# A change to a kernel

A Trainium2 kernel in raw Bass. Each change is traced through the code before it is run; then its result is given, and at the end why.

## The inputs

From the reference program:

~~~python
D_MODEL = 1024
BATCH = 1
SEQ = 512
DEPTH = 1
GRID_W = 64
CTX_LEN = 256
RET_HEADS = 4
RET_DK = 128
RET_DV = 128
RET_CHUNK = 128
WIN_HEADS = 8
WIN_KV_HEADS = 2
WIN_HEAD_DIM = 64
WINDOW = 128
WIN_BLOCK = 128
NA_HEADS = 8
NA_HEAD_DIM = 64
NA_ROWS_MAX = 8
NA_COLS = 16
N_EXPERTS = 16
EXPERT_HIDDEN = 1024
CAPACITY_FACTOR = 2
N_BRANCHES = 3
N_MOD = 6
ROPE_BASE = 10000.0
EPS = 1e-6
NEG_INF = -1e30
RET_QK = RET_HEADS * RET_DK
RET_V = RET_HEADS * RET_DV
WIN_Q = WIN_HEADS * WIN_HEAD_DIM
WIN_KV = WIN_KV_HEADS * WIN_HEAD_DIM
NA_W = NA_HEADS * NA_HEAD_DIM
IN_SPLITS = (('q_r', RET_QK), ('k_r', RET_QK), ('v_r', RET_V), ('g_r', RET_V),
             ('q_w', WIN_Q), ('k_w', WIN_KV), ('v_w', WIN_KV),
             ('q_n', NA_W), ('k_n', NA_W), ('v_n', NA_W),
             ('gates', N_BRANCHES * D_MODEL))
IN_COLS = 2 * RET_QK + 2 * RET_V + WIN_Q + 2 * WIN_KV + 3 * NA_W + N_BRANCHES * D_MODEL
KV_NAMES = ('k_r', 'v_r', 'k_w', 'v_w', 'k_n', 'v_n')
def setup_inputs(seed=0):
    out = dict(first_inputs(seed))
    for name, value in second_inputs(seed + 1).items():
        if name != "x":
            out[name + "_2"] = value
    return out
def setup_inputs(seed=0):
    import zlib
    import numpy as np
    out = dict(_drawn_inputs(seed))
    spreads = {}
    factors = {'b_mod': 2.985,
     'g_mix': 7.649,
     'g_ffn': 7.759,
     'ret_gn': 8.0,
     'win_sink': 8.0,
     'na_rpb': 8.0,
     'mla_q_norm_2': 8.0,
     'mla_kv_norm_2': 6.026,
     'gla_af_b_2': 5.416,
     'gla_ab_b_2': 5.725,
     'pool_scale_2': 4.481,
     'gla_af_w2_2': 3.973,
     'gla_ab_w2_2': 3.941,
     'gla_norm_2': 4.794}
    for name, (base, spread) in spreads.items():
        noise = np.random.default_rng([zlib.crc32(name.encode()), seed]).standard_normal(out[name].shape)
        drawn = base * np.exp(spread * noise) if base else spread * noise
        out[name] = jnp.asarray(drawn.astype(out[name].dtype))
    for name, factor in factors.items():
        out[name] = (out[name] * factor).astype(out[name].dtype)
    return out
~~~

## The kernel

This version passes the check below. Parts that the changes do not touch are left out, as marked.

~~~python
import concourse.bass as bass
from concourse import mybir
from contextlib import ExitStack
import numpy as np
P = 128
D = 1024
KT = D // P
CTX, SEQ = 256, 512
TOK = CTX + SEQ
TT = TOK // P
EPS = 1e-6
NE, CAP, FF = 16, 64, 1024
# ... lines 13 to 18 left out
ALL = ((0, 384), (384, 384))
# ... lines 20 to 23 left out
B2 = dict(q=0, kv=256, kr=384, mgate=416, px=928, pgate=1440, gq=1952, gk=2208, gv=2464, af=2976,
          ab=2992, ggate=3008, merge=3520)
LAYERS = (0, 1)
# ... lines 27 to 31 left out
def stream_plan():
    def cols(w, lead, name, c0, n):
        return [((name, t), w, lead, None, np.arange(c0 + t * P, c0 + t * P + P)) for t in range(n)]
    def rhs(w, lead, name, c0, n, per=2):
# ... lines 36 to 49 stand in the diff
            for g in (f, f + 1):
                c0 = B1["gates"] + b * D + g * P
# ... lines 52 to 65 stand in the diff
        small[0:16] = B2["af"] + np.arange(16)
        small[32:48] = B2["ab"] + np.arange(16)
# ... lines 68 to 74 stand in the diff
        ukv = np.arange(8)[:, None] * 128 + np.arange(64)[None, :]
# ... lines 76 to 89 left out
def is_split(name):
    if name[0] == "branch" and len(name) == 4 and name[1:3] == WHOLE_BRANCH:
        return False
    return (name[0] if isinstance(name[0], str) else name[0][0]) in SPLIT
def padded_tiles(n):
    per = NSLOT * (UNIT // 1024)
    return -(-n // per) * per
PARAMS = (("bmod", 96), ("gmix", 16), ("gffn", 8), ("gfinal", 8), ("cond", 16), ("cond2", 16),
          ("retgn", 4), ("sink", 8), ("decay", 8)) + tuple(
# ... lines 99 to 131 left out
    flip = np.zeros((P, P), f)
# ... lines 133 to 142 left out
    row, col = (t // 64).astype(f), (t % 64).astype(f)
# ... lines 144 to 172 left out
def program(nc, dram, scratch, out):
# ... lines 174 to 177 left out
    plan = [p[0] for p in stream_plan()]
    rounds = padded_tiles(len(plan)) // (NSLOT * 2)
    with ExitStack() as ctx:
        def sbuf(name, cols):
            return ctx.enter_context(nc.sbuf_tensor(name, [P, cols], f32))
        with nc.sbuf_tensor("residual", [P, KT * TOK], f32) as R, nc.sbuf_tensor("hidden", [P, KT * TOK], f32) as H:
            R3, H3 = (a[:, :].rearrange("p (k t) -> p k t", k=KT) for a in (R, H))
# ... lines 185 to 187 left out
        parts = ctx.enter_context(nc.sbuf_tensor("weight_parts", [P, 4096], f32r))[:, :]
        parts = parts.rearrange("p (s x n) -> p s x n", s=2, x=2)
        split_tiles = [n for n, name in enumerate(plan) if is_split(name)]
        split_reader = []
        par = sbuf("params_sb", NPAR)
        con = sbuf("consts_sb", NCONST)
        with nc.sbuf_tensor("arena", [P, ARENA], f32) as arena:
            pass
        arena_parts = ctx.enter_context(nc.sbuf_tensor("arena_parts", [P, ARENA], f32r))
        small = sbuf("small", 520)
        psum = ctx.enter_context(nc.psum_tensor("psum", [P, 8 * 512], f32))
# ... lines 199 to 205 left out
        psum_full = sem("psum_full")
        group_no = {}
        def cols(*name):
            g = group_no[name]
            return psum[:, (g % 3) * 1024:(g % 3) * 1024 + 1024]
        def C(name, n=None):
            a, b = CCOL[name]
            return con[:, a:b]
        def Pm(name):
            a, b = PCOL[name]
            return par[:, a:b]
        def area(at, n):
            assert at + n <= ARENA, (at, n, ARENA)
            return arena[:, at:at + n]
        def split(ap, **kw):
            (k, v), = kw.items()
            return ap.rearrange(f"p ({k} n) -> p {k} n", **kw)
# ... lines 223 to 232 left out
        modA = split(small[:, 0:96], a=48)
        gmA = split(small[:, 96:112], a=KT)
# ... lines 235 to 241 stand in the diff
        sums = small[:, 248:264]
        esink = small[:, 264:280]
# ... lines 244 to 265 left out
            def next(self, name, n=1):
                self.seen[name] = self.seen.get(name, 0) + n
                return sem(name), self.at(self.seen[name], name)
# ... lines 269 to 271 left out
            def sig(self, name, n=1):
                self.made[name] = self.made.get(name, 0) + n
                self.last = (sem(name), self.made[name], name)
                return sem(name), n
            def read(self, *name):
                g = group_no[name]
                self.last = (psum_free[g % 3], g // 3 + 1, "slot")
                return psum_free[g % 3], 1
            def own(self):
                s, v, key = self.last
                return s, self.at(v, key)
            def written(self, *name):
                return psum_full, self.at(group_no[name] + 1, "groups")
            def taken(self, *name):
                g = group_no[name]
                return psum_free[g % 3], self.at(g // 3 + 1, "slot")
# ... lines 288 to 300 left out
        RET = 6144
# ... lines 302 to 313 left out
        WIN = 6144
# ... lines 315 to 320 left out
        NA = 6144
        nQ, nK = split(area(NA, 2048), a=4), split(area(NA + 2048, 3072), a=4)
        nV = split(area(NA + 5120, 3072), a=TT)
        AT2 = NA + 8192
# ... lines 325 to 327 left out
        MRG = 9216
# ... lines 329 to 354 left out
            return (3 * f + 2 * b + g - f) % 4
# ... lines 356 to 362 stand in the diff
            return (split(area(at, 2 * TOK), a=2), split(area(at + 2 * TOK, 2 * TOK), a=2),
# ... lines 364 to 397 left out
        M = 6144
# ... lines 399 to 425 left out
        def _(pe):
            E = Eng(pe, "pe")
            state = dict(g=0, tile=0, owed=0, ended=0, token=0)
            def group(*name):
                g = state["g"]
                group_no[name] = g
                state["g"] += 1
                if g >= 3:
                    pe.wait_ge(psum_free[g % 3], E.at(g // 3, "slot"))
                return psum[:, (g % 3) * 1024:(g % 3) * 1024 + 1024]
            def mm(o, lhsT, rhs, start, stop):
                return nc.tensor.matmul(o, lhsT, rhs, start=start, stop=stop)
            def flip(o, a):
                return nc.tensor.transpose(o, a, C("ident")[0:a.shape[0], 0:a.shape[0]])
            def refill(ins):
                if state["owed"]:
                    ins.then_inc(sem("weights_used"), state["owed"])
                    state["owed"] = 0
            def weights(*name):
                n = state["tile"]
                assert plan[n] == name, (plan[n], name)
                state["tile"] += 1
                if n % 2 == 0:
                    u = n // 2
                    pe.wait_ge(loaded[u % NSLOT], E.at(16 * (u // NSLOT + 1), "ring"))
                at = (n // 2 % NSLOT) * UNIT + (n % 2) * 1024
                return ring[:, at:at + 1024]
            def done(n=1):
                for _ in range(n):
                    state["ended"] += 1
                    if state["ended"] % 2 == 0:
                        state["owed"] += 1
# ... lines 458 to 489 left out
            def project_tokens(tiles, name):
                ps = [group(*name, p) for p in range(TT // 2)]
                for i, tile in enumerate(tiles):
# ... lines 493 to 507 left out
                        split_reader.append((sem("token_tile_used"), state["token"]))
# ... lines 509 to 535 stand in the diff
                ps = group("stat", name)
                for i, src in enumerate(srcs):
# ... lines 538 to 600 left out
            def branch_product(key, b, g, hi, lo):
                ps = group("branch", key, b, g)
                for t in range(4):
                    y_hi, y_lo = branch_high(key, b, t), branch_low(key, b, t)
                    half = (384,) * 2 if y_hi.shape[1] == TOK else (512,)
# ... lines 606 to 632 left out
            def w_out(key, tiles, chunks):
                for f in range(KT):
# ... lines 635 to 641 stand in the diff
            for t in range(4):
                project_tile(("k_r", t), ("k_r", t), ALL)
# ... lines 644 to 663 left out
            def ret_values(h):
                ps = group("rY", h)
                for pr in range(3):
                    pe.wait_ge(*E.taken("rS", h, pr))
                    n = 3 * h + pr
                    for i in range(2):
                        kt = 2 * pr + i
                        ins = mm(ps[:, 0:SEQ], rV[:, kt, h * P:(h + 1) * P], rP[:, n % 4, i * 512:(i + 1) * 512],
                                 kt == 0, kt == TT - 1)
# ... lines 673 to 684 stand in the diff
# ... lines 685 to 702 left out
# ... lines 703 to 712 stand in the diff
# ... lines 713 to 724 left out
# ... lines 725 to 730 stand in the diff
            for p in range(TT // 2):
# ... lines 732 to 737 stand in the diff
# ... lines 738 to 757 left out
            for tt in range(4):
                for k in range(KT):
# ... lines 760 to 770 stand in the diff
                ins = nc.tensor.transpose(ps[:, tt * NE:(tt + 1) * NE], eC[0:NE, tt * P:(tt + 1) * P],
                                          C("ident")[0:NE, 0:NE])
# ... lines 773 to 852 left out
            assert state["owed"] == 1 and state["tile"] % 2 == 0, state
# ... lines 854 to 873 left out
# ... lines 874 to 882 stand in the diff
                for t in range(2):
                    project_tile((("gk", l), t), ("gk", l, t), ALL)
                project_tokens([(("gv", l), i) for i in range(4)], ("gv", l))
                project_tile(("small", l), ("small", l), ALL)
                w2 = weights("decay_w2", l)
                pe.wait_ge(*E.taken("small", l))
                for d in range(2):
                    for t in range(2):
                        ps = group("decay", l, d, t)
                        for ci, (c0, n) in enumerate(ALL):
                            ins = mm(ps[:, ci * 512:ci * 512 + n], w2[32 * d:32 * d + 16, t * P:(t + 1) * P],
                                     gSM[32 * d:32 * d + 16, c0:c0 + n], True, True)
# ... lines 895 to 901 stand in the diff
                        ps = group("KT", l, d, cp)
                        for i in range(2):
                            for t in range(2):
                                c = 2 * cp + i
# ... lines 906 to 911 stand in the diff
# ... lines 912 to 924 left out
                for c in OWN_CHUNKS[l]:
                    QI, QS, KS, QZ = gChunk(c % 2)
# ... lines 927 to 950 left out
                project_tile((("ggate", l), 0), ("ggate", l, 0), own)
# ... lines 952 to 955 left out
                    project_tile((("ggate", l), t), ("ggate", l, t), own)
# ... lines 957 to 1021 left out
        def _(act):
            E = Eng(act, "act")
            act_ = nc.scalar.activation
            def square(src, k, view):
                if k >= 4:
                    act.wait_ge(*E.next("squares_added"))
                dst = nSq[:, (k - 1) % 3, :] if k else nRs
                act_(view(dst), view(src[:, k, :]), ACT.Square).then_inc(*E.sig("squares_ready"))
                if k == KT - 1:
                    E.seen["squares_added"] += 3
            def squares(src, view=lambda a: a, before=None):
                for k in range(KT):
                    if before:
                        before(k)
                    square(src, k, view)
# ... lines 1037 to 1041 left out
            def pick_tokens(c0, n):
                return lambda a: a[:, c0:c0 + n]
            def pick_heads(t0, t1):
                return lambda a: split(a, h=4)[:, :, t0:t1]
            def high():
                i = E.made.get("high_written", 0)
                n = split_tiles[i]
                act.wait_ge(loaded[n // 2 % NSLOT], 16 * (n // 2 // NSLOT + 1))
                if i >= 2:
# ... lines 1051 to 1056 stand in the diff
                for p in range(TT // 2):
                    evac((*name, p), dst[:, 2 * p:2 * p + 2, :].rearrange("p a n -> p (a n)"), n=1024)
            def shift_in(mod, col, chunks, parted=True):
                for k in range(KT):
                    act.wait_ge(*E.next("scaled_ready"))
                    if chunks is ALL:
                        act_(H3[:, k, 0:CTX], H3[:, k, 0:CTX], ACT.Identity, bias=mod[:, col + k, 1:2])
                    ins = act_(H3[:, k, CTX:TOK], H3[:, k, CTX:TOK], ACT.Identity, bias=mod[:, col + k, 0:1])
                    if not parted:
                        ins.then_inc(*E.sig("ffn_hidden_ready"))
                        continue
                    ins.then_inc(*E.sig("act_step"))
                    act.wait_ge(*E.own())
                    act_(Hhi[:, k, :], H3[:, k, :], ACT.Copy).then_inc(*E.sig("hidden_high"))
            def evac(name, dst, chunks=None, n=None, func=ACT.Copy, rows=(0, P), ahead=False, **kw):
# ... lines 1072 to 1075 left out
                src = ps[:, 0:n] if chunks is None else bank_view(ps, chunks)
                act_(dst, src, func, **kw).then_inc(*E.read(*name))
            def attention(name, pw, sink=False, before=None):
                pP, pT, _ = pw
                us = units(ATT[name])
                base = unit_base[name]
                def exps(i):
                    t, hh, qi = us[i]
                    L, _ = spans(name, qi)
# ... lines 1085 to 1109 left out
            def gates(key, chunks):
# ... lines 1111 to 1129 left out
                for k in range(KT):
                    act_(mHi[:, k, v], mMG[:, k, v], ACT.Copy).then_inc(*E.sig("merged_high"))
            act.wait_ge(*E.next("params_loaded", 16))
            act_(cond.rearrange("p a b -> p (a b)"), Pm("cond"), ACT.Silu).then_inc(*E.sig("cond_ready"))
            act_(cond2.rearrange("p a b -> p (a b)"), Pm("cond2"), ACT.Silu).then_inc(*E.sig("cond2_ready"))
            act_(lt1, Pm("decay"), ACT.Abs).then_inc(*E.sig("act_step"))
            act.wait_ge(*E.own())
            act_(lt2, lt1, ACT.Exp, scale=-1.0).then_inc(*E.sig("act_step"))
# ... lines 1138 to 1144 stand in the diff
            shift_in(modA, 0, ALL)
# ... lines 1146 to 1152 left out
            for h in range(4):
                act.wait_ge(*E.next("exponent_ready"))
# ... lines 1155 to 1161 stand in the diff
                act_(rSq[:, h, :], A3[:, h, :], ACT.Square).then_inc(*E.sig("head_squares"))
            root("ret", pick_heads(0, 4))
            act.wait_ge(*E.own())
            act_(tick[:, 0:1], C("eps"), ACT.Copy).then_inc(*E.sig("act_stage_done"))
            for t in range(4):
# ... lines 1167 to 1172 stand in the diff
            act.wait_ge(*E.own())
            act_(tick[:, 0:1], C("eps"), ACT.Copy).then_inc(*E.sig("act_stage_done"))
            for t in range(4):
# ... lines 1176 to 1179 left out
                act_(nQb[64:128, t, :], ps[64:128, 0:SEQ], ACT.Copy, scale=0.125).then_inc(*E.read("q_n", t))
# ... lines 1181 to 1186 stand in the diff
            act.wait_ge(*E.own())
            act_(tick[:, 0:1], C("eps"), ACT.Copy).then_inc(*E.sig("act_stage_done"))
# ... lines 1189 to 1198 stand in the diff
            act_(tick[:, 0:1], C("eps"), ACT.Copy).then_inc(*E.sig("act_stage_done"))
# ... lines 1200 to 1206 left out
            for tt in range(4):
# ... lines 1208 to 1213 stand in the diff
                evac((tag, "exp_gate"), eSG, n=1024, func=ACT.Silu)
# ... lines 1215 to 1223 left out
            for l in LAYERS:
                own = ALL if l == 0 else IMG
                view = (lambda a: a) if l == 0 else img
                if l == 0:
                    act.wait_ge(*E.next("ctx2_loaded", 16))
                    squares(R3, before=lambda k: act.wait_ge(*E.next("residual_ready")))
                else:
                    squares(R3, before=lambda k: act.wait_ge(*E.next("residual_updated")))
                high()
# ... lines 1233 to 1239 stand in the diff
                    evac(("gk", l, t), tok_view(gK[:, t, :], ALL), ALL, ahead=True)
                token_evac(("gv", l), gV)
                evac(("small", l), tok_view(gSM, ALL), ALL, ahead=True)
                for d in range(2):
                    for t in range(2):
                        act.wait_ge(*E.written("decay", l, d, t))
                        ps = cols("decay", l, d, t)
                        bias = Pm(("afb", "abb")[d] + str(l))[:, t:t + 1]
# ... lines 1248 to 1250 left out
                act.wait_ge(*E.next("decay_abs", 4))
# ... lines 1252 to 1263 stand in the diff
                    for cp in range(3):
                        at = d * 1536 + cp * 512
                        evac(("KT", l, d, cp), gKT[:, at:at + 512], n=512)
                def chunk_exps(c):
                    QI, QS, KS, _ = gChunk(c % 2)
# ... lines 1269 to 1275 left out
                for c in OWN_CHUNKS[l]:
# ... lines 1277 to 1281 left out
                    src = split(ps, b=2)[:, :, 0:256].rearrange("p b (t n) -> p t b n", t=2)
# ... lines 1283 to 1347 left out
        def _(dve):
            E = Eng(dve, "dve")
            V = nc.vector
            stt, tt_, ts_ = V.scalar_tensor_tensor, V.tensor_tensor, V.tensor_scalar
            def add_square(k, view=lambda a: a):
                dve.wait_ge(*E.next("squares_ready", 1 if k > 1 else 2))
                dve.wait_ge(*E.own())
                tt_(view(nRs), view(nRs), view(nSq[:, (k - 1) % 3, :]), ALU.add).then_inc(*E.sig("squares_added"))
# ... lines 1356 to 1465 left out
            def merge(key, chunks):
# ... lines 1467 to 1471 left out
                for f in range(0, KT, 2):
                    for b in range(3):
                        for g in (f, f + 1):
# ... lines 1475 to 1483 left out
                            if b:
                                ins = tt_(o, o, to, ALU.add)
                                if b == 1:
                                    ins.then_inc(*E.sig("dve_step"))
# ... lines 1488 to 1490 left out
                v = slice(0, TOK) if chunks is ALL else slice(CTX, TOK)
# ... lines 1492 to 1512 stand in the diff
            dve.wait_ge(*E.next("consts_loaded", 16))
            ts_(nsink, Pm("sink"), -1.0, None, ALU.mult)
            dve.wait_ge(*E.next("decay_ln"))
            ts_(lt2, Pm("decay"), 0.0, None, ALU.min).then_inc(*E.sig("dve_step"))
            dve.wait_ge(*E.own())
            tt_(lg, lt2, lt1, ALU.subtract).then_inc(*E.sig("dve_step"))
# ... lines 1519 to 1530 stand in the diff
            for t in range(4):
# ... lines 1532 to 1534 left out
            def exponents(h):
# ... lines 1536 to 1539 left out
                ts_(e, rDist, 0.0, lg[:, h:h + 1], ALU.max, ALU.mult).then_inc(*E.sig("dve_step"))
                dve.wait_ge(*E.own())
# ... lines 1542 to 1547 stand in the diff
# ... lines 1548 to 1552 left out
                ins.then_inc(*E.sig("dve_step"))
                dve.wait_ge(*E.own())
                for pr in range(3):
# ... lines 1556 to 1560 left out
                    for i in range(2):
                        kt = 2 * pr + i
                        w = rCW[:, kt, :] if kt < 2 else e[:, 640 - P * (kt - 2):640 - P * (kt - 2) + 512]
                        ins = stt(rP[:, n % 4, i * 512:(i + 1) * 512], ps[:, i * 512:(i + 1) * 512],
                                  128 ** -0.5, w, ALU.mult, ALU.mult)
                    ins.then_inc(*E.read("rS", h, pr))
            for h in range(4):
# ... lines 1568 to 1573 stand in the diff
            ps = cols("stat", "ret")
            ts_(by_head(var), by_head(ps[:, 0:4 * TT]), 1.0 / P, EPS, ALU.mult, ALU.add)\
                .then_inc(*E.read("stat", "ret"))
# ... lines 1577 to 1595 left out
# ... lines 1596 to 1606 stand in the diff
            dve.wait_ge(*E.next("act_stage_done"))
            dve.wait_ge(*E.next("pool_stage_done"))
            img = lambda a: a[:, CTX:TOK]
# ... lines 1610 to 1617 left out
                V.tensor_copy(tick[:, 4:5], R3[:, f, TOK - 1:TOK]).then_inc(*E.sig("residual_ready"))
# ... lines 1619 to 1635 left out
            V.reciprocal(r16, s16).then_inc(*E.sig("dve_step"))
# ... lines 1637 to 1639 left out
# ... lines 1640 to 1645 stand in the diff
                V.max(top8[0:NE, :], a).then_inc(*E.sig("dve_step"))
                dve.wait_ge(*E.own())
                V.match_replace(b, top8[0:NE, :], a, -1.0).then_inc(*E.sig("dve_step"))
                dve.wait_ge(*E.own())
            ts_(eM[0:NE, :], eW[0:NE, (CAP // 8) % 2, :], 0.0, None, ALU.is_lt).then_inc(*E.sig("dve_step"))
# ... lines 1651 to 1653 left out
            V.tensor_tensor_scan(eC[0:NE, :], eA[0:NE, :], eM[0:NE, :], 0.0, ALU.mult, ALU.add).then_inc(*E.sig("dve_step"))
# ... lines 1655 to 1709 left out
            for q in range(4):
                dve.wait_ge(*E.written("comb", q))
                ps = cols("comb", q)
                for i in range(2):
# ... lines 1714 to 1716 left out
                    if i == 0:
                        ins.then_inc(*E.sig("residual_ready"))
                    else:
# ... lines 1720 to 1729 stand in the diff
            for k in range(KT):
                stt(R3[:, k, CTX:TOK], R3[:, k, CTX:TOK], Pm("gfinal")[:, k:k + 1], ps[:, CTX:TOK],
                    ALU.mult, ALU.mult).then_inc(*E.sig("residual_ready"))
            spread_done("final")
            for l in LAYERS:
# ... lines 1735 to 1742 stand in the diff
                    dve.wait_ge(*E.next("residual_ready", 3 * KT))
# ... lines 1744 to 1748 left out
                for d in range(2):
                    for t in range(2):
# ... lines 1751 to 1753 left out
                        bias = Pm(("afb", "abb")[d] + L)[:, t:t + 1]
# ... lines 1755 to 1781 left out
# ... lines 1782 to 1787 stand in the diff
# ... lines 1788 to 1798 left out
                def chunk_exponents(c):
                    QI, QS, KS, _ = gChunk(c % 2)
# ... lines 1801 to 1815 left out
                def chunk_products(c):
                    QI, QS, KS, QZ = gChunk(c % 2)
# ... lines 1818 to 1878 left out
                V.tensor_copy(v, ps[:, q0:q0 + qn]).then_inc(*E.sig("dve_step"))
# ... lines 1880 to 2090 left out
    plan = stream_plan()
    out = np.zeros((padded_tiles(len(plan)), P, 1024), np.float32)
    for i, (name, w, lead, rows, cols) in enumerate(plan):
# ... lines 2094 to 2113 left out
    both = lambda a, b: np.stack([col(a), col(b)], 2).reshape(P, -1)
# ... lines 2115 to 2131 left out
def kernel(**inputs):
# ... lines 2133 to 2148 left out
    dram = {k[3:]: nc.dram_tensor(k, v.shape, f32, kind="ExternalInput").ap() for k, v in arrays.items()}
# ... lines 2150 to 2154 left out
~~~

## The check

Each version is built for the chip and then run in the instruction-level simulator with its race detector on. The run must end, and the outputs must be finite and agree with the reference within bounds. A version can fail by a data race, a semaphore race, a deadlock, NaN or inf, wrong values, a read of memory that it has not written, or a refusal by the build. The simulator fills memory that was never written with NaN and refuses most reads of bytes that still belong to an earlier tile.

## Change 1, to the kernel above

~~~diff
--- before.py
+++ after.py
@@ -36,14 +36,21 @@
         return [((name, i), w, lead, np.arange(i * per * P, (i + 1) * per * P), np.arange(c0, c0 + n))
                 for i in range(KT // per)]
     out = []
-    for b in range(6):
-        out += rhs("w_mod", (0,), ("mod1", b), b * D, D, per=1)
+    def mod1(b):
+        return rhs("w_mod", (0,), ("mod1", b), b * D, D, per=1)
+    def mod2(l, b):
+        return rhs("mod_w_2", (l,), (("mod2", l), b), b * D, D, per=1)
+    out += mod1(0) + mod1(1)
     out += cols("w_in", (0,), "q_r", B1["q_r"], 4) + cols("w_in", (0,), "k_r", B1["k_r"], 4)
     out += rhs("w_in", (0,), "v_r", B1["v_r"], 512) + cols("w_in", (0,), "g_r", B1["g_r"], 4)
+    for b in range(2, 6):
+        out += mod1(b)
     out += [(("q_w", t), "w_in", (0,), None, B1["q_w"] + window_q_cols(t)) for t in range(4)]
     out += cols("w_in", (0,), "k_w", B1["k_w"], 1) + cols("w_in", (0,), "v_w", B1["v_w"], 1)
+    out += mod2(0, 0)
     out += cols("w_in", (0,), "q_n", B1["q_n"], 4) + cols("w_in", (0,), "k_n", B1["k_n"], 4)
     out += rhs("w_in", (0,), "v_n", B1["v_n"], 512)
+    out += mod2(0, 1)
     win_rows = np.concatenate([window_q_cols(t) for t in range(4)])
     for f in range(0, KT, 2):
         for b, w, rows in ((0, "w_ret", None), (1, "w_win", win_rows), (2, "w_na", None)):
@@ -52,14 +59,13 @@
                 out.append((("gate", b, g), "w_in", (0,), None, np.arange(c0, c0 + P)))
             out.append((("branch", b, f), w, (0,), rows, np.arange(f * P, f * P + 2 * P)))
     out += cols("w_out", (0,), "w_out", 0, KT)
+    out += mod2(0, 2)
     for j in range(PAIRS):
         for kind in ("exp_gate", "exp_up", "exp_down"):
             both = [rhs("w_" + kind, (0, 2 * j + e), (kind, j, e), 0, FF, per=1) for e in (0, 1)]
             out += [tile for k in range(KT) for tile in (both[0][k], both[1][k])]
     for l in LAYERS:
         w = "w_in_2"
-        for b in range(3):
-            out += rhs("mod_w_2", (l,), (("mod2", l), b), b * D, D, per=1)
         out += cols(w, (l,), ("gq", l), B2["gq"], 2) + cols(w, (l,), ("gk", l), B2["gk"], 2)
         out += rhs(w, (l,), ("gv", l), B2["gv"], 512)
         small = np.full(P, -1)
@@ -68,7 +74,10 @@
         small[64:96] = B2["kr"] + np.arange(32)
         out.append((("small", l), w, (l,), None, small))
         out.append((("decay_w2", l), None, (l,), None, None))
-        out += cols(w, (l,), ("mq", l), B2["q"], 2) + cols(w, (l,), ("ggate", l), B2["ggate"], 4)
+        mq = cols(w, (l,), ("mq", l), B2["q"], 2)
+        if l == 0:
+            mq = mod2(1, 0) + mq[:1] + mod2(1, 1) + mq[1:] + mod2(1, 2)
+        out += mq + cols(w, (l,), ("ggate", l), B2["ggate"], 4)
         out += cols(w, (l,), ("mkv", l), B2["kv"], 1)
         for h in (0, 4):
             out.append((("uq", l, h), "mla_w_uq_2", (l,), None, np.arange(h * 96, h * 96 + 384)))
@@ -235,7 +244,6 @@
         gmF = small[:, 112:120]
         cond = split(small[:, 120:136], a=KT)
         cond2 = split(small[:, 136:152], a=KT)
-        modB = split(small[:, 152:200], a=24)
         gmB = split(small[:, 200:216], a=KT)
         pgB = split(small[:, 216:232], a=KT)
         negmax = small[:, 232:248]
@@ -356,7 +364,10 @@
         def gate_before(f, b, g):
             n = 3 * f + 2 * b + g - f - 4
             return n // 2 % 3, 2 * (n // 6) + n % 2
-        modRow = {"mod1": area(0, 6 * D), ("mod2", 0): area(MRG, 3 * D), ("mod2", 1): area(MRG, 3 * D)}
+        modB = [split(Pm("bmod2" + str(l)), a=24) for l in LAYERS]
+        modRow = {("mod1", b): area((0 if b < 2 else 25664) + 256 * (b % 2), 256) for b in range(6)}
+        modRow.update({(("mod2", 0), b): area(25664 + 256 * (b % 2), 256) for b in range(3)})
+        modRow.update({(("mod2", 1), b): area(23296 + 256 * b, 256) for b in range(3)})
         nSq = split(area(ARENA - 4 * TOK, 3 * TOK), a=3)
         nRs = area(ARENA - TOK, TOK)
         def attn_area(at):
@@ -509,27 +520,27 @@
                     else:
                         split_reader.append((psum_full, state["g"]))
                     done()
-            def modulation(name, blocks, c):
-                for b in range(blocks):
-                    ps = group(name, "row", b)
-                    for k in range(KT):
-                        w = weights((name, b), k)
-                        for half in range(2):
-                            ins = mm(ps[64 * half:64 * half + 2, half * 512:(half + 1) * 512], c[:, k, :],
-                                     w[:, half * 512:(half + 1) * 512], k == 0, k == KT - 1)
-                            if half == 0:
-                                refill(ins)
-                        done()
-                    ins.then_inc(psum_full, 1)
-                pe.wait_ge(*E.taken(name, "row", blocks - 1))
-                ps = group(name)
-                for half in range(2):
-                    rows = slice(64 * half, 64 * half + 2)
-                    for i in range(4 * blocks):
-                        at = half * 512 + 2 * i
-                        ins = nc.tensor.transpose(ps[:, at:at + 2], modRow[name][rows, i * P:(i + 1) * P],
+            def modulation_sums(name, b, c):
+                ps = group(name, "row", b)
+                for k in range(KT):
+                    w = weights((name, b), k)
+                    for g in range(4):
+                        ins = mm(ps[32 * g:32 * g + 2, 0:256], c[:, k, :], w[:, g * 256:(g + 1) * 256],
+                                 k == 0, k == KT - 1)
+                        if g == 0:
+                            refill(ins)
+                    done()
+                ins.then_inc(psum_full, 1)
+            def modulation_turn(name, b, free=True):
+                pe.wait_ge(*E.taken(name, "row", b))
+                ps = group(name, "column", b)
+                for g in range(4):
+                    rows = slice(32 * g, 32 * g + 2)
+                    for i in range(2):
+                        at = 2 * (2 * g + i)
+                        ins = nc.tensor.transpose(ps[:, at:at + 2], modRow[name, b][rows, i * P:(i + 1) * P],
                                                   C("ident")[rows, rows])
-                        if half == 0 and i == 0:
+                        if free:
                             refill(ins)
                 ins.then_inc(psum_full, 1)
             def token_sums(name, srcs, tiles):
@@ -635,7 +646,10 @@
                     project_tile(tiles(f), ("out", key, f), chunks, first=f == 0, src=(mHi, mLo),
                                  ready="merged_parts")
             pe.wait_ge(*E.next("cond_ready"))
-            modulation("mod1", 6, cond)
+            modulation_sums("mod1", 0, cond)
+            modulation_sums("mod1", 1, cond)
+            modulation_turn("mod1", 0)
+            modulation_turn("mod1", 1)
             statistics("mix", range(TT))
             for t in range(4):
                 project_tile(("q_r", t), ("q_r", t), IMG, first=t == 0)
@@ -673,12 +687,16 @@
                 ins.then_inc(psum_full, 1)
             for h in range(4):
                 ret_scores(h)
+                if h:
+                    modulation_turn("mod1", 1 + h)
+                modulation_sums("mod1", 2 + h, cond)
                 ret_values(h)
             for h in range(4):
                 pe.wait_ge(*E.taken("rY", h))
                 ps = group("rmean", h)
                 ins = mm(ps[:, 0:SEQ], C("ones"), A3[:, h, :], True, True)
                 ins.then_inc(psum_full, 1)
+            modulation_turn("mod1", 5)
             pe.wait_ge(*E.next("head_squares", 4))
             token_sums("ret", [rSq[:, h, :] for h in range(4)], range(4))
             project_tile(("q_w", 0), ("q_w", 0), IMG)
@@ -703,10 +721,13 @@
             rotations(("q_w",), C("rot_w"), lambda t: wQ[:, t, :], range(4))
             pe.wait_ge(*E.taken("k_w"))
             rotations(("k_w",), C("rot_w"), lambda t: wK[:, CTX:TOK], range(1))
+            pe.wait_ge(*E.next("cond2_ready"))
+            modulation_sums(("mod2", 0), 0, cond2)
             pe.wait_ge(*E.next("rotated", 5))
             pe.wait_ge(*E.next("window_keys_padded"))
             pe.wait_ge(*E.next("second_keys_padded"))
             pe.wait_ge(*E.taken("v_w"))
+            modulation_turn(("mod2", 0), 0)
             def win_score(ps, t, hh, qi):
                 L, tiles = spans("win", qi)
                 q = wQ[:, t, qi * P:(qi + 1) * P]
@@ -725,6 +746,7 @@
             for t in range(4):
                 project_tile(("k_n", t), ("k_n", t), ALL)
             project_tokens([("v_n", i) for i in range(4)], ("v_n",))
+            modulation_sums(("mod2", 0), 1, cond2)
             for t in range(4):
                 pe.wait_ge(*E.taken("q_n", t))
                 pe.wait_ge(*E.taken("k_n", t))
@@ -732,6 +754,7 @@
                 pe.wait_ge(*E.taken("v_n", p))
             pe.wait_ge(*E.next("bias_ready", 8))
             pe.wait_ge(*E.next("queries_padded"))
+            modulation_turn(("mod2", 0), 1)
             def na_score(ps, t, hh, qi):
                 q = (nQ, nQb)[hh][:, t, qi * P:(qi + 1) * P]
                 k = nK[:, t, :]
@@ -760,11 +783,13 @@
                     ins = mm(ps[:, tt * NE:(tt + 1) * NE], H3[:, k, CTX + tt * P:CTX + (tt + 1) * P], eWR[:, k, :],
                              k == 0, k == KT - 1)
             ins.then_inc(psum_full, 1)
+            modulation_sums(("mod2", 0), 2, cond2)
             pe.wait_ge(*E.next("router_softmax"))
             ps = group("affT")
             for tt in range(4):
                 ins = flip(ps[0:NE, tt * P:(tt + 1) * P], aff[:, tt, :])
             ins.then_inc(psum_full, 1)
+            modulation_turn(("mod2", 0), 2, free=False)
             pe.wait_ge(*E.next("slots_ready"))
             ps = group("pos")
             for tt in range(4):
@@ -874,9 +899,6 @@
             statistics("final", range(2, TT))
             for l in LAYERS:
                 own = ALL if l == 0 else IMG
-                if l == 0:
-                    pe.wait_ge(*E.next("cond2_ready"))
-                modulation(("mod2", l), 3, cond2)
                 statistics(("pre", l), range(TT))
                 for t in range(2):
                     project_tile((("gq", l), t), ("gq", l, t), own, first=t == 0)
@@ -895,7 +917,11 @@
                         ins.then_inc(psum_full, 1)
                 done()
                 for t in range(2):
+                    if l == 0:
+                        modulation_sums(("mod2", 1), t, cond2)
                     project_tile((("mq", l), t), ("mq", l, t), own)
+                if l == 0:
+                    modulation_sums(("mod2", 1), 2, cond2)
                 pe.wait_ge(*E.next("decayed_keys", 2))
                 for d in range(2):
                     for cp in range(3):
@@ -906,6 +932,9 @@
                                 ins = flip(ps[:, (2 * i + t) * P:(2 * i + t + 1) * P],
                                            gT1[:, 2 * d + t, c * P:(c + 1) * P])
                         ins.then_inc(psum_full, 1)
+                if l == 0:
+                    for b in range(3):
+                        modulation_turn(("mod2", 1), b)
                 for p in range(TT // 2):
                     pe.wait_ge(*E.taken("gv", l, p))
                 for d in range(2):
@@ -1051,6 +1080,13 @@
                     act.wait_ge(*split_reader[i - 2])
                 at = (n // 2 % NSLOT) * UNIT + (n % 2) * 1024
                 act_(parts[:, i % 2, 0, :], ring[:, at:at + 1024], ACT.Copy).then_inc(*E.sig("high_written"))
+            def modulation_rows(name, b):
+                act.wait_ge(*E.written(name, "row", b))
+                ps = cols(name, "row", b)
+                for g in range(4):
+                    rows = slice(32 * g, 32 * g + 2)
+                    ins = act_(modRow[name, b][rows, :], ps[rows, 0:256], ACT.Copy)
+                ins.then_inc(*E.read(name, "row", b))
             def token_evac(name, dst):
                 for i in range(4):
                     high()
@@ -1138,7 +1174,9 @@
             act.wait_ge(*E.own())
             act_(lt1, lt2, ACT.Ln, bias=1.0).then_inc(*E.sig("decay_ln"))
             act.wait_ge(*E.next("residual_loaded", 16))
+            modulation_rows("mod1", 0)
             squares(R3)
+            modulation_rows("mod1", 1)
             high()
             high()
             root("mix", pick_tokens(0, TT))
@@ -1155,7 +1193,9 @@
                 e = rE if h % 2 == 0 else YC[:, 0:DW]
                 act_(e, e, ACT.Exp).then_inc(*E.sig("decay_ready"))
                 if h:
+                    modulation_rows("mod1", 1 + h)
                     evac(("rY", h - 1), A3[:, h - 1, :], n=512)
+            modulation_rows("mod1", 5)
             evac(("rY", 3), A3[:, 3, :], n=512)
             for h in range(4):
                 act.wait_ge(*E.taken("rmean", h))
@@ -1167,6 +1207,7 @@
                 evac(("q_w", t), wQ[:, t, :], IMG, scale=0.125, ahead=True)
             evac(("k_w",), tok_view(wK, ALL), ALL, ahead=True)
             evac(("v_w",), wV.rearrange("p a n -> p (a n)"), n=TOK, ahead=True)
+            modulation_rows(("mod2", 0), 0)
             act.wait_ge(*E.next("dve_stage_done"))
             act.wait_ge(*E.next("pool_stage_done"))
             attention("win", attn_area(AT1), sink=True)
@@ -1181,6 +1222,7 @@
             for t in range(4):
                 evac(("k_n", t), tok_view(nK[:, t, :], ALL), ALL, ahead=True)
             token_evac(("v_n",), nV)
+            modulation_rows(("mod2", 0), 1)
             act.wait_ge(*E.next("dve_stage_done"))
             act.wait_ge(*E.next("pool_stage_done"))
             attention("na", attn_area(AT2))
@@ -1189,10 +1231,12 @@
             act.wait_ge(*E.next("dve_stage_done"))
             act.wait_ge(*E.next("pool_stage_done"))
             gates(0, IMG)
-            for f in range(KT - 2):
-                high()
             img = lambda a: a[:, CTX:TOK]
-            squares(R3, img, before=lambda k: act.wait_ge(*E.next("residual_ready")))
+            for k in range(KT):
+                if k < KT - 2:
+                    high()
+                act.wait_ge(*E.next("residual_ready"))
+                square(R3, k, img)
             root("ffn", pick_tokens(2, 4))
             shift_in(modA, 24, IMG, parted=False)
             act.wait_ge(*E.own())
@@ -1208,6 +1252,7 @@
                 ins = act_(aff[:, tt, :], ps[:, tt * NE:(tt + 1) * NE], ACT.Exp, bias=m16[:, tt:tt + 1],
                            accum_out=s16[:, tt:tt + 1])
             ins.then_inc(*E.read("router"))
+            modulation_rows(("mod2", 0), 2)
             for q in (0, 2):
                 evac(("PG", q), ePG[:, 2 * q:2 * q + 2, :].rearrange("p a n -> p (a n)"), n=1024)
             def pair(tag):
@@ -1233,7 +1278,7 @@
                 high()
                 root(("pre", l), pick_tokens(0, TT))
                 act.wait_ge(*E.next("residual_saved", 16))
-                shift_in(modB, 0, ALL)
+                shift_in(modB[l], 0, ALL)
                 for t in range(2):
                     evac(("gq", l, t), tok_view(gQ[:, t, :], own), own, scale=0.125, ahead=True)
                 for t in range(2):
@@ -1252,12 +1297,16 @@
                 act_(flat, flat, ACT.Exp, scale=-1.0).then_inc(*E.sig("act_step"))
                 act.wait_ge(*E.own())
                 act_(flat, flat, ACT.Ln, bias=1.0).then_inc(*E.sig("gla_ln"))
+                if l == 0:
+                    modulation_rows(("mod2", 1), 0)
                 act.wait_ge(*E.next("scans_ready"))
                 last = gB.rearrange("p a (c n) -> p (a c) n", n=P)[:, :, P - 1:P]
                 act_(expT.rearrange("p (a b) -> p a b", b=1), last, ACT.Exp, scale=1.0 / 16)\
                     .then_inc(*E.sig("chunk_decay_ready"))
                 for t in range(2):
                     evac(("mq", l, t), tok_view(mRaw[:, t, :], own), own, ahead=True)
+                    if l == 0:
+                        modulation_rows(("mod2", 1), 1 + t)
                 act.wait_ge(*E.next("key_exponents"))
                 act_(flat, flat, ACT.Exp, scale=1.0 / 16).then_inc(*E.sig("key_decays"))
                 for d in range(2):
@@ -1492,21 +1541,13 @@
                 for k in range(KT):
                     dve.wait_ge(*E.next("merged_high"))
                     tt_(mLo[:, k, v], mMG[:, k, v], mHi[:, k, v], ALU.subtract).then_inc(*E.sig("merged_parts"))
-            def modulation(name, mod, bias, gm, gain):
-                for b in range(mod.shape[1] // 8):
-                    dve.wait_ge(*E.written(name, "row", b))
-                    ps = cols(name, "row", b)
-                    V.tensor_copy(modRow[name][0:2, b * 512:(b + 1) * 512], ps[0:2, 0:512])
-                    V.tensor_copy(modRow[name][64:66, b * 512:(b + 1) * 512], ps[64:66, 512:1024])\
-                        .then_inc(*E.read(name, "row", b))
-                dve.wait_ge(*E.written(name))
-                ps = cols(name)
-                n = mod.shape[1]
-                by_half = lambda a: a.rearrange("p (b h n) -> p b h n", h=2, n=8)
-                src = split(ps, h=2)[:, :, 0:n].rearrange("p h (b n) -> p b h n", n=8)
-                tt_(by_half(mod.rearrange("p a b -> p (a b)")), src, by_half(Pm(bias)), ALU.add)\
-                    .then_inc(*E.read(name))
-                dve.wait_ge(*E.taken(name))
+            def modulation_add(name, b, mod, bias):
+                dve.wait_ge(*E.written(name, "column", b))
+                ps = cols(name, "column", b)
+                tt_(mod[:, 8 * b:8 * b + 8, :], split(ps[:, 0:16], a=8), split(Pm(bias)[:, 16 * b:16 * b + 16], a=8),
+                    ALU.add).then_inc(*E.read(name, "column", b))
+                dve.wait_ge(*E.taken(name, "column", b))
+            def gained(gm, mod, gain):
                 stt(gm, mod[:, 8:16, :], 1.0, split(Pm(gain), a=KT), ALU.add, ALU.mult).then_inc(*E.sig("dve_step"))
                 dve.wait_ge(*E.own())
             dve.wait_ge(*E.next("params_loaded", 16))
@@ -1519,12 +1560,11 @@
             dve.wait_ge(*E.own())
             ts_(lg[:, 4:8], lg[:, 4:8], -1.0, None, ALU.mult).then_inc(*E.sig("dve_step"))
             dve.wait_ge(*E.own())
-            modulation("mod1", modA, "bmod", gmA, "gmix")
-            stt(gmF.rearrange("p (a b) -> p a b", b=1), modA[:, 32:40, 0:1], 1.0,
-                       Pm("gffn").rearrange("p (a b) -> p a b", b=1), ALU.add, ALU.mult).then_inc(*E.sig("dve_step"))
-            dve.wait_ge(*E.own())
             dve.wait_ge(*E.next("residual_loaded", 16))
             add_squares()
+            modulation_add("mod1", 0, modA, "bmod")
+            modulation_add("mod1", 1, modA, "bmod")
+            gained(gmA, modA, "gmix")
             inverse_std("mix", 0, TT, D)
             scale_and_part("mix", lambda k, c: gmA[:, k, c:c + 1])
             dve.wait_ge(*E.next("ret_tables_loaded", 16))
@@ -1542,6 +1582,8 @@
                 tt_(e, e, x2, ALU.add).then_inc(*E.sig("exponent_ready"))
             exponents(0)
             for h in range(4):
+                if h:
+                    modulation_add("mod1", 1 + h, modA, "bmod")
                 if h < 3:
                     exponents(h + 1)
                 dve.wait_ge(*E.next("decay_ready"))
@@ -1568,6 +1610,9 @@
                 dve.wait_ge(*E.written("rmean", h))
                 ps = cols("rmean", h)
                 stt(A3[:, h, :], ps[:, 0:512], -1.0 / P, A3[:, h, :], ALU.mult, ALU.add).then_inc(*E.read("rmean", h))
+            modulation_add("mod1", 5, modA, "bmod")
+            stt(gmF.rearrange("p (a b) -> p a b", b=1), modA[:, 32:40, 0:1], 1.0,
+                       Pm("gffn").rearrange("p (a b) -> p a b", b=1), ALU.add, ALU.mult).then_inc(*E.sig("dve_step"))
             dve.wait_ge(*E.own())
             by_head = lambda a: split(a, h=4)[:, :, 0:4]
             dve.wait_ge(*E.written("stat", "ret"))
@@ -1596,11 +1641,13 @@
             V.tensor_copy(wKb[64:128, :], wK[64:128, :]).then_inc(*E.sig("dve_step"))
             dve.wait_ge(*E.own())
             V.memset(wK[64:128, :], 0.0).then_inc(*E.sig("window_keys_padded"))
+            modulation_add(("mod2", 0), 0, modB[0], "bmod20")
             attention("win", attn_area(AT1), split(YB, a=4), 0, sink=True)
             dve.wait_ge(*E.own())
             V.memset(tick[:, 1:2], 0.0).then_inc(*E.sig("dve_stage_done"))
             dve.wait_ge(*E.next("act_stage_done"))
             dve.wait_ge(*E.next("pool_stage_done"))
+            modulation_add(("mod2", 0), 1, modB[0], "bmod20")
             attention("na", attn_area(AT2), split(YC, a=4), 0)
             dve.wait_ge(*E.own())
             V.memset(tick[:, 1:2], 0.0).then_inc(*E.sig("dve_stage_done"))
@@ -1640,6 +1687,7 @@
             dve.wait_ge(*E.written("affT"))
             ps = cols("affT")
             V.tensor_copy(eW[0:NE, 0, :], ps[0:NE, 0:512]).then_inc(*E.read("affT"))
+            modulation_add(("mod2", 0), 2, modB[0], "bmod20")
             dve.wait_ge(*E.taken("affT"))
             for n in range(CAP // 8):
                 a, b = eW[0:NE, n % 2, :], eW[0:NE, (n + 1) % 2, :]
@@ -1720,10 +1768,11 @@
                         ins.then_inc(*E.read("comb", q))
                         dve.wait_ge(*E.taken("comb", q))
                         V.tensor_copy(tick[:, 4:5], R3[:, f, TOK - 1:TOK]).then_inc(*E.sig("residual_ready"))
-                if q:
-                    add_square(2 * q - 1, img)
-                    add_square(2 * q, img)
-            add_square(KT - 1, img)
+                if q >= 2:
+                    add_square(2 * q - 3, img)
+                    add_square(2 * q - 2, img)
+            for k in range(KT - 3, KT):
+                add_square(k, img)
             inverse_std("final", 2, 4, D)
             dve.wait_ge(*E.written("rstd", "final"))
             ps = cols("rstd", "final")
@@ -1735,8 +1784,8 @@
                 own = ALL if l == 0 else IMG
                 view = (lambda a: a) if l == 0 else (lambda a: a[:, CTX:TOK])
                 L = str(l)
-                modulation(("mod2", l), modB, "bmod2" + L, gmB, "pre" + L)
-                tt_(pgB, modB[:, 16:24, :], split(Pm("post" + L), a=KT), ALU.mult).then_inc(*E.sig("dve_step"))
+                gained(gmB, modB[l], "pre" + L)
+                tt_(pgB, modB[l][:, 16:24, :], split(Pm("post" + L), a=KT), ALU.mult).then_inc(*E.sig("dve_step"))
                 dve.wait_ge(*E.own())
                 if l == 0:
                     dve.wait_ge(*E.next("ctx2_loaded", 16))
@@ -1782,6 +1831,9 @@
                 for d in range(2):
                     a = flat(gT1[:, 2 * d:2 * d + 2, :])
                     tt_(a, a, flat(gK), ALU.mult).then_inc(*E.sig("decayed_keys"))
+                if l == 0:
+                    for b in range(3):
+                        modulation_add(("mod2", 1), b, modB[1], "bmod21")
                 for d, order in enumerate(SCAN):
                     for n, c in enumerate(order[:-1]):
                         dve.wait_ge(*E.written("U", l, d, c))
~~~

### Trace

1. The diff, hunk by hunk.
- Plan: mod1 blocks 2–5 move behind g_r. mod2(0,b) go behind v_w, v_n and w_out. mod2(1,b) are woven around the two layer-0 mq tiles.
- modB moves from `small` into the `bmod2l` columns of `par`. modRow becomes 256-column pieces at arena 0, 25664 and 23296.
- PE: `modulation` becomes `modulation_sums` (quadrant rows 32g, columns 0:256) and `modulation_turn` (16 columns of one group). The calls are spread over the program.
- ACT: `modulation_rows` evacuates the sums, and the w_out `high()` calls interleave with the squares.
- DVE: `modulation_add` and `gained` replace `modulation`, and the final squares lag further.

2. Do plan names and PE order agree? `rhs(..., ("mod1", b), ...)` makes `(("mod1", b), k)`, which is what `weights((name, b), k)` asks for. In layer 0 the plan has mod2(1,0), mq0, mod2(1,1), mq1, mod2(1,2). PE runs sums 0, mq 0, sums 1, mq 1, sums 2. The orders match.

3. Are values laid out right? Row piece g holds columns 256g to 256g+255. Piece i of it is turned into column pair `2 * (2 * g + i)`: g=0,i=0 gives 0; g=1,i=1 gives 6; g=3,i=1 gives 14. `split(ps[:, 0:16], a=8)` then gives mod[:, 8b + 2g + i, c]. Identity block 96:98 by 96:98 matches the rows. In-place `mod` over `Pm(bias)` names the same elements, each read once and written once. The layout holds.

4. Do the sums legally share a bank? Their outputs start at 0, 32, 64 and 96 in one bank, on different quadrants. The Trainium skill's PSUM page says that zero regions are per bank and quadrant, so four open groups are independent. The starts are legal column tiles.

5. Do the turns collide? The four sources start at rows 0, 32, 64, 96 with two partitions each, and all write columns 0:16 of one bank. The same page says different row tiles may not write one bank at the same time; the removed code used `half * 512`, one bank per row tile. This is a real hazard for the chip. Whether the simulator reports it is not shown, so it stays possible.

6. Does `refill` put two increments of one kind on a turn? It fires only while `owed` is nonzero, so on the first transpose; the last carries psum_full. No clash there.

7. How deep is the weight ring? Each unit holds two tiles (`(n % 2) * 1024`), so 8192 bytes per partition. Known SBUF: residual and hidden 2 × 24576 = 49152; weight_parts 16384; small 2080; the arena must reach 25664 + 512 = 26176 columns for `area` to assert true, which is 104704 bytes. The sum is 172320. The SBUF page gives about 208 KiB usable, so about 40,500 bytes remain before params and consts. That allows at most NSLOT = 4, eight tiles.

8. Can ACT then still convert ahead? `high()` does `act.wait_ge(loaded[n // 2 % NSLOT], 16 * (n // 2 // NSLOT + 1))`. It blocks ACT until unit u is loaded, and a slot is reused only after `weights_used` reports the old unit consumed by PE. So ACT must never ask for a tile more than the ring ahead of what PE can consume without ACT.

9. Run layer 0 on ACT. Two `high()` calls come before `root(("pre", l), ...)`. Then gq evacuates twice and gk twice with `ahead=True`. Then `token_evac` prints `for i in range(4):` `high()` before any `evac((*name, p), ...)`. The `ahead` body is left out; read as one `high()` each, which fits the `KT - 2` count at w_out (a standing lead of two), the highs are 2 + 2 + 2 + 4 = 10. The split tiles are gq0, gq1, gk0, gk1, gv0–gv3, small, then mq0. So the tenth, called inside `token_evac(("gv", l), gV)` before its evacuations, wants mq0.

10. Where is mq0 now? After gv3 come small (+1), decay_w2 (+2), eight tiles of mod2(1,0) (+3 to +10), and mq0 at +11. With four units, its slot becomes free only when tile about +3, the first modulation tile, has been consumed. Before the change mq0 stood at +3, within the ring.

11. Can PE reach +3 without ACT? `project_tokens` opens `ps = [group(*name, p) for p in range(TT // 2)]`, three groups, all three slots. The next project_tile needs `pe.wait_ge(psum_free[g % 3], ...)` for gv part 0, which only ACT's evac frees. ACT stands in `high()` for mq0, ahead of that evac. PE waits for ACT, ACT for the loader, the loader for PE. That is a cycle.

12. Is there an earlier instance? For v_n the same `token_evac` runs four highs first. With the lead of two, the last two want tiles past v_n. Plan numbers: mod1(0,1) 0–15, q_r to g_r 16–31, mod1(2–5) 32–63, q_w 64–67, k_w 68, v_w 69, mod2(0,0) 70–77, q_n 78–81, k_n 82–85, v_n 86–89, mod2(0,1) 90–97. The next split tile is at 98 or later, unit 49. It needs unit 45, tiles 90 and 91, consumed; `modulation_sums(("mod2", 0), 1, cond2)` cannot take a group while v_n's three are unread. It is the same cycle, sooner.

13. Still earlier: q_w0 is tile 64. No explicit `high()` is printed between the rY loop and the q_w evacuations, so the lead would be taken during the g_r evacuations, whose lines are left out. Unit 32 then needs unit 28, mod1 block 5. PE reaches that only after `modulation_turn("mod1", 3)` and others, which wait for `modulation_rows` later on ACT.

14. Do the other moves matter? The w_out highs now sit between `residual_ready` waits, one per k, and no modulation tiles separate w_out tiles, so that loop does not stretch the distance. `modulation_add` waits on each column group, and its `taken` wait orders later readers.

15. Weighing: the row-tile bank hazard is possible but may go unreported. The ring cycle does not depend on schedule; it rests on the printed order in `high` and `token_evac`, the SBUF bound, and one `high()` per `ahead`. It would stop the run well before any output. The forecast is a deadlock, with doubt left by the unseen `ahead` and `SPLIT` lines.

Verdict before the run: it deadlocks (chance of passing: 30 in 100).

### Result

The version failed with a data race.

~~~text
PsumBankConflict: PSUM bank conflict (core 0): PE WRITE(psum) and the earlier PE WRITE(psum) both use PSUM bank 4, partitions 0-31, and nothing orders them: the earlier instruction is PE instruction #66 and engine PE is only synchronized with PE instructions through #33. PSUM collision: two Tensor Engine matmuls from different row tiles (stationary operands at SBUF partitions 0 and 32, tiling mode 32x128) write the same PSUM bank quadrant (partitions 0-127 and 0-127) without ordering. The PE array runs different row tiles of one tiling mode concurrently; on trn2 this is NRT error 1004 (PSUM_COLLISION) at 4 or more fp32 columns per matmul and silently wrong sums at 1-2 columns.
Prior Instruction I-127 :  PE Matmult out=[dt.float32@psum_set+2050:[[4096, 128], [1, 2]]] in=[dt.float32@consts_sb_set:[[1345, 2], [1, 2]], dt.float32@arena_set+128:[[26379, 2], [1, 128]]] start_tensor_calc=True stop_tensor_calc=True is_transpose=True tile_size=(32, 128) tile_position=(0, 0) 
Current Instruction I-128 :  PE Matmult out=[dt.float32@psum_set+2052:[[4096, 128], [1, 2]]] in=[dt.float32@consts_sb_set+43072:[[1345, 2], [1, 2]], dt.float32@arena_set+844128:[[26379, 2], [1, 128]]] start_tensor_calc=True stop_tensor_calc=True is_transpose=True tile_size=(32, 128) tile_position=(32, 0) 
~~~

## Trying a fix

Step 5 found it: `modulation_turn` writes columns 2050 (row tile 0, I-127) and 2052 (row tile 32, I-128) of bank 4 unordered. Each row tile must await its predecessor's completion; a PE semaphore supplies that with layout unchanged. `mod1` additions also move after `rS` evacuation.

~~~diff
--- before.py
+++ after.py
@@ -536,4 +536,7 @@
                 ps = group(name, "column", b)
                 for g in range(4):
+                    if g:
+                        ins.then_inc(*E.sig("row_tile_turned"))
+                        pe.wait_ge(*E.own())
                     rows = slice(32 * g, 32 * g + 2)
                     for i in range(2):
@@ -1583,6 +1586,4 @@
             exponents(0)
             for h in range(4):
-                if h:
-                    modulation_add("mod1", 1 + h, modA, "bmod")
                 if h < 3:
                     exponents(h + 1)
@@ -1607,4 +1608,6 @@
                                   128 ** -0.5, w, ALU.mult, ALU.mult)
                     ins.then_inc(*E.read("rS", h, pr))
+                if h:
+                    modulation_add("mod1", 1 + h, modA, "bmod")
             for h in range(4):
                 dve.wait_ge(*E.written("rmean", h))
~~~

Three completion waits order the four row tiles; `psum_full` keeps its count. The hidden second fault is likely a cycle: the column group needs `rS(h,0)` free, while DVE would wait for that column before evacuating `rS`. Moving `modulation_add` later opens it. Left-out `ahead` and `NSLOT` lines leave the ring deadlock of steps 9 to 13 possible, as does arena overlap, so confidence is about even. Chance of passing: 52 in 100.

The patched version deadlocked.

~~~text
DeadlockException: Deadlock detected!
simulate(): machine quiescent with 28 timeline(s) still parked — deadlock:
  core 0 I-13257: parked on SemWait { wait: SyncWait { sync_type: semaphore, id: 103, ant_name: Some("weights_loaded0"), wait_mode: sem_ge_imm, wait_value: Some(144), wait_reg: None }, receive_overhead_ns: 4 }
  core 0 I-15903: parked on SemWait { wait: SyncWait { sync_type: semaphore, id: 153, ant_name: Some("decay_ready"), wait_mode: sem_ge_imm, wait_value: Some(1), wait_reg: None }, receive_overhead_ns: 11 }
  core 0 I-18686: parked on SemWait { wait: SyncWait { sync_type: semaphore, id: 148, ant_name: Some("high_written"), wait_mode: sem_ge_imm, wait_value: Some(17), wait_reg: None }, receive_overhead_ns: 35 }
  core 0 I-18688: parked on DeviceAcquire { device: Engine { engine: Pool, component: WAIT_STAGE }, role: OTHER, parts: DeviceParts { mask: 65535, mode: 0 } }
[cut]
~~~

### A second try, on top of the first

The first fault is gone; another that it hid now shows. `weights_loaded0` at 144 is 16 * 9: with four slots, unit 32, tile 64, `q_w` 0. It is also the split tile that `high_written` 17 awaits. Step 13 named this cycle: `high()` likely runs during a `g_r` evacuation, ahead of `decay_ready`, while unit 28 holds mod1 block 5, whose sums need ACT. The `out += mod1(b)` loop set it off. The same slip follows `v_w`, `v_n` and `decay_w2`. This repair is to leave at most one eight-tile block between split tiles where a lead stands, consumed while only two earlier groups are unread. Blocks are therefore separated at printed gaps, never straight behind token tiles; mod1 block 5 goes behind `w_out`, where no lead stands. The message is cut.

~~~diff
--- before.py
+++ after.py
@@ -44,12 +44,12 @@
     out += cols("w_in", (0,), "q_r", B1["q_r"], 4) + cols("w_in", (0,), "k_r", B1["k_r"], 4)
     out += rhs("w_in", (0,), "v_r", B1["v_r"], 512) + cols("w_in", (0,), "g_r", B1["g_r"], 4)
-    for b in range(2, 6):
-        out += mod1(b)
+    out += mod1(2)
     out += [(("q_w", t), "w_in", (0,), None, B1["q_w"] + window_q_cols(t)) for t in range(4)]
     out += cols("w_in", (0,), "k_w", B1["k_w"], 1) + cols("w_in", (0,), "v_w", B1["v_w"], 1)
     out += mod2(0, 0)
-    out += cols("w_in", (0,), "q_n", B1["q_n"], 4) + cols("w_in", (0,), "k_n", B1["k_n"], 4)
+    k_n = cols("w_in", (0,), "k_n", B1["k_n"], 4)
+    out += cols("w_in", (0,), "q_n", B1["q_n"], 4) + mod1(3)
+    out += k_n[:2] + mod1(4) + k_n[2:] + mod2(0, 1)
     out += rhs("w_in", (0,), "v_n", B1["v_n"], 512)
-    out += mod2(0, 1)
     win_rows = np.concatenate([window_q_cols(t) for t in range(4)])
     for f in range(0, KT, 2):
@@ -60,5 +60,5 @@
             out.append((("branch", b, f), w, (0,), rows, np.arange(f * P, f * P + 2 * P)))
     out += cols("w_out", (0,), "w_out", 0, KT)
-    out += mod2(0, 2)
+    out += mod1(5) + mod2(0, 2)
     for j in range(PAIRS):
         for kind in ("exp_gate", "exp_up", "exp_down"):
@@ -67,5 +67,10 @@
     for l in LAYERS:
         w = "w_in_2"
-        out += cols(w, (l,), ("gq", l), B2["gq"], 2) + cols(w, (l,), ("gk", l), B2["gk"], 2)
+        out += cols(w, (l,), ("gq", l), B2["gq"], 2)
+        if l == 0:
+            out += mod2(1, 0)
+        out += cols(w, (l,), ("gk", l), B2["gk"], 2)
+        if l == 0:
+            out += mod2(1, 1)
         out += rhs(w, (l,), ("gv", l), B2["gv"], 512)
         small = np.full(P, -1)
@@ -77,5 +82,5 @@
         mq = cols(w, (l,), ("mq", l), B2["q"], 2)
         if l == 0:
-            mq = mod2(1, 0) + mq[:1] + mod2(1, 1) + mq[1:] + mod2(1, 2)
+            mq = mq + mod2(1, 2)
         out += mq + cols(w, (l,), ("ggate", l), B2["ggate"], 4)
         out += cols(w, (l,), ("mkv", l), B2["kv"], 1)
@@ -689,9 +694,9 @@
                                  kt == 0, kt == TT - 1)
                 ins.then_inc(psum_full, 1)
+            modulation_sums("mod1", 2, cond)
             for h in range(4):
                 ret_scores(h)
-                if h:
-                    modulation_turn("mod1", 1 + h)
-                modulation_sums("mod1", 2 + h, cond)
+                if h == 1:
+                    modulation_turn("mod1", 2)
                 ret_values(h)
             for h in range(4):
@@ -700,5 +705,4 @@
                 ins = mm(ps[:, 0:SEQ], C("ones"), A3[:, h, :], True, True)
                 ins.then_inc(psum_full, 1)
-            modulation_turn("mod1", 5)
             pe.wait_ge(*E.next("head_squares", 4))
             token_sums("ret", [rSq[:, h, :] for h in range(4)], range(4))
@@ -722,9 +726,9 @@
             for t in range(4):
                 pe.wait_ge(*E.taken("q_w", t))
+            pe.wait_ge(*E.next("cond2_ready"))
+            modulation_sums(("mod2", 0), 0, cond2)
             rotations(("q_w",), C("rot_w"), lambda t: wQ[:, t, :], range(4))
             pe.wait_ge(*E.taken("k_w"))
             rotations(("k_w",), C("rot_w"), lambda t: wK[:, CTX:TOK], range(1))
-            pe.wait_ge(*E.next("cond2_ready"))
-            modulation_sums(("mod2", 0), 0, cond2)
             pe.wait_ge(*E.next("rotated", 5))
             pe.wait_ge(*E.next("window_keys_padded"))
@@ -748,7 +752,10 @@
                 project_tile(("q_n", t), ("q_n", t), IMG)
             for t in range(4):
+                if t % 2 == 0:
+                    modulation_sums("mod1", 3 + t // 2, cond)
+                    modulation_turn("mod1", 3 + t // 2)
                 project_tile(("k_n", t), ("k_n", t), ALL)
+            modulation_sums(("mod2", 0), 1, cond2)
             project_tokens([("v_n", i) for i in range(4)], ("v_n",))
-            modulation_sums(("mod2", 0), 1, cond2)
             for t in range(4):
                 pe.wait_ge(*E.taken("q_n", t))
@@ -787,4 +794,5 @@
                              k == 0, k == KT - 1)
             ins.then_inc(psum_full, 1)
+            modulation_sums("mod1", 5, cond)
             modulation_sums(("mod2", 0), 2, cond2)
             pe.wait_ge(*E.next("router_softmax"))
@@ -793,4 +801,5 @@
                 ins = flip(ps[0:NE, tt * P:(tt + 1) * P], aff[:, tt, :])
             ins.then_inc(psum_full, 1)
+            modulation_turn("mod1", 5, free=False)
             modulation_turn(("mod2", 0), 2, free=False)
             pe.wait_ge(*E.next("slots_ready"))
@@ -906,6 +915,10 @@
                 for t in range(2):
                     project_tile((("gq", l), t), ("gq", l, t), own, first=t == 0)
+                if l == 0:
+                    modulation_sums(("mod2", 1), 0, cond2)
                 for t in range(2):
                     project_tile((("gk", l), t), ("gk", l, t), ALL)
+                if l == 0:
+                    modulation_sums(("mod2", 1), 1, cond2)
                 project_tokens([(("gv", l), i) for i in range(4)], ("gv", l))
                 project_tile(("small", l), ("small", l), ALL)
@@ -921,6 +934,4 @@
                 done()
                 for t in range(2):
-                    if l == 0:
-                        modulation_sums(("mod2", 1), t, cond2)
                     project_tile((("mq", l), t), ("mq", l, t), own)
                 if l == 0:
@@ -1196,8 +1207,8 @@
                 e = rE if h % 2 == 0 else YC[:, 0:DW]
                 act_(e, e, ACT.Exp).then_inc(*E.sig("decay_ready"))
+                if h == 1:
+                    modulation_rows("mod1", 2)
                 if h:
-                    modulation_rows("mod1", 1 + h)
                     evac(("rY", h - 1), A3[:, h - 1, :], n=512)
-            modulation_rows("mod1", 5)
             evac(("rY", 3), A3[:, 3, :], n=512)
             for h in range(4):
@@ -1224,7 +1235,9 @@
                 act_(nQb[64:128, t, :], ps[64:128, 0:SEQ], ACT.Copy, scale=0.125).then_inc(*E.read("q_n", t))
             for t in range(4):
+                if t % 2 == 0:
+                    modulation_rows("mod1", 3 + t // 2)
                 evac(("k_n", t), tok_view(nK[:, t, :], ALL), ALL, ahead=True)
+            modulation_rows(("mod2", 0), 1)
             token_evac(("v_n",), nV)
-            modulation_rows(("mod2", 0), 1)
             act.wait_ge(*E.next("dve_stage_done"))
             act.wait_ge(*E.next("pool_stage_done"))
@@ -1256,4 +1269,5 @@
                            accum_out=s16[:, tt:tt + 1])
             ins.then_inc(*E.read("router"))
+            modulation_rows("mod1", 5)
             modulation_rows(("mod2", 0), 2)
             for q in (0, 2):
@@ -1285,6 +1299,10 @@
                 for t in range(2):
                     evac(("gq", l, t), tok_view(gQ[:, t, :], own), own, scale=0.125, ahead=True)
+                if l == 0:
+                    modulation_rows(("mod2", 1), 0)
                 for t in range(2):
                     evac(("gk", l, t), tok_view(gK[:, t, :], ALL), ALL, ahead=True)
+                if l == 0:
+                    modulation_rows(("mod2", 1), 1)
                 token_evac(("gv", l), gV)
                 evac(("small", l), tok_view(gSM, ALL), ALL, ahead=True)
@@ -1301,6 +1319,4 @@
                 act.wait_ge(*E.own())
                 act_(flat, flat, ACT.Ln, bias=1.0).then_inc(*E.sig("gla_ln"))
-                if l == 0:
-                    modulation_rows(("mod2", 1), 0)
                 act.wait_ge(*E.next("scans_ready"))
                 last = gB.rearrange("p a (c n) -> p (a c) n", n=P)[:, :, P - 1:P]
@@ -1309,6 +1325,6 @@
                 for t in range(2):
                     evac(("mq", l, t), tok_view(mRaw[:, t, :], own), own, ahead=True)
-                    if l == 0:
-                        modulation_rows(("mod2", 1), 1 + t)
+                if l == 0:
+                    modulation_rows(("mod2", 1), 2)
                 act.wait_ge(*E.next("key_exponents"))
                 act_(flat, flat, ACT.Exp, scale=1.0 / 16).then_inc(*E.sig("key_decays"))
@@ -1608,13 +1624,10 @@
                                   128 ** -0.5, w, ALU.mult, ALU.mult)
                     ins.then_inc(*E.read("rS", h, pr))
-                if h:
-                    modulation_add("mod1", 1 + h, modA, "bmod")
+                if h == 1:
+                    modulation_add("mod1", 2, modA, "bmod")
             for h in range(4):
                 dve.wait_ge(*E.written("rmean", h))
                 ps = cols("rmean", h)
                 stt(A3[:, h, :], ps[:, 0:512], -1.0 / P, A3[:, h, :], ALU.mult, ALU.add).then_inc(*E.read("rmean", h))
-            modulation_add("mod1", 5, modA, "bmod")
-            stt(gmF.rearrange("p (a b) -> p a b", b=1), modA[:, 32:40, 0:1], 1.0,
-                       Pm("gffn").rearrange("p (a b) -> p a b", b=1), ALU.add, ALU.mult).then_inc(*E.sig("dve_step"))
             dve.wait_ge(*E.own())
             by_head = lambda a: split(a, h=4)[:, :, 0:4]
@@ -1651,4 +1664,9 @@
             dve.wait_ge(*E.next("act_stage_done"))
             dve.wait_ge(*E.next("pool_stage_done"))
+            modulation_add("mod1", 3, modA, "bmod")
+            modulation_add("mod1", 4, modA, "bmod")
+            stt(gmF.rearrange("p (a b) -> p a b", b=1), modA[:, 32:40, 0:1], 1.0,
+                       Pm("gffn").rearrange("p (a b) -> p a b", b=1), ALU.add, ALU.mult).then_inc(*E.sig("dve_step"))
+            dve.wait_ge(*E.own())
             modulation_add(("mod2", 0), 1, modB[0], "bmod20")
             attention("na", attn_area(AT2), split(YC, a=4), 0)
@@ -1691,4 +1709,5 @@
             ps = cols("affT")
             V.tensor_copy(eW[0:NE, 0, :], ps[0:NE, 0:512]).then_inc(*E.read("affT"))
+            modulation_add("mod1", 5, modA, "bmod")
             modulation_add(("mod2", 0), 2, modB[0], "bmod20")
             dve.wait_ge(*E.taken("affT"))
~~~

Each gap now holds eight tiles, so ACT's request two split tiles ahead needs only the block's first unit or two, which PE can reach with one free group. Rows, turns and additions follow the new order. New risks are arena reuse at 25664 and 23296 at earlier moments, left-out readers of `modA`, and left-out `q_n`, `g_r` and `v_w` calls placed otherwise than assumed. With so many moved calls, failure stays somewhat likelier than a pass. Chance of passing: 42 in 100.

The patched version passed the check.

The pass confirms that both patches together clear the bank conflict and the ring deadlock; the patched version was not run on a chip. The completion waits cure the first fault, but give up overlap between row tiles. The new plan and the calls moved with it cure the second, but take mod1 blocks 3 to 5 out of the retention loop. "Each gap now holds eight tiles" is false: `out += mod1(5) + mod2(0, 2)` puts sixteen behind `w_out`. The second try rests on left-out lines: the `g_r` evacuations, the body behind `ahead=True`, and where `high()` runs for `q_n`, whose evacuation loop is printed only in part. The `rS` move was never tested alone. "Each row tile must await its predecessor's completion" is too strict: row tiles whose outputs lie in different banks need no wait, so two of the four could be paired over the group's two banks; this was not tried.

## Why change 1 failed

The deciding rule is in the Trainium skill's PSUM page and in the message: different row tiles of one tiling mode may not write one bank and quadrant unordered, even at disjoint columns. The kernel before the change turned rows 0 and 64, but `half * 512` gave each row tile its own bank.

A chip may give wrong values here without an error: for two TensorE writes from different row tiles into one bank and quadrant, the PSUM page measured silently wrong sums at 1 to 2 columns, and each write here has 2.

The second run showed the rule of the ring: an engine may wait for a load only if the slot's old unit can be consumed without that engine's later work. Before the change, the four `q_w` tiles stood straight behind `g_r`, so the conversions made ahead stayed within the ring.

The trace in hindsight. Step 5 named the exact fault and its rule, then left it "possible" because "Whether the simulator reports it is not shown". The check runs with a race detector and lists a data race among the faults that fail a version. Nothing in the `for g in range(4):` loop waited between transposes, so the pair was unordered on every schedule.

Step 15 then ranked it below the ring cycle. `modulation_turn("mod1", 0)` comes before the first `project_tile`, so this fault is met first.

The ring cycle was real too, as the deadlock after the first try showed, at the place that step 13 gave. Its other places, those in steps 9 to 12 and the one behind `v_w`, were mended in the patched version but never ran unmended.

Step 14 closed `modulation_add` too quickly. At h = 1, DVE waited there for the column group before reading `cols("rS", h, pr)`, while that group likely needs the slot of `("rS", 1, 0)` freed by DVE. The first try moved the addition before any run could show that further likely deadlock.

To carry over. When transposes or matmuls of one tiling mode take operands from different 32-partition row tiles, check that their outputs lie in different PSUM banks or quadrants, or that a wait or an explicit drain orders them; disjoint columns of one bank and quadrant are not enough. When tiles are put between others in a load ring, check that an engine working ahead never waits for a slot that only its own later work can free.
